# A change to a kernel

A Trainium2 kernel in Tile. Each change is traced through the code before it is run; then its result is given, and at the end why.

## The inputs

From the reference program:

~~~python
D_MODEL = 1024
BATCH = 1
SEQ = 256
DEPTH = 1
CHUNK = 64
Q_BLOCK = 128
HEAD_DIM = 64
D_MIX = D_MODEL
SB_HEADS = 8
SB_WIDTH = SB_HEADS * HEAD_DIM
RW_WIDTH = D_MIX - SB_WIDTH
RW_HEADS = RW_WIDTH // HEAD_DIM
DECAY_LORA = 64
AAA_LORA = 64
GATE_LORA = 128
RW_PROJ = 3 * RW_WIDTH + DECAY_LORA + AAA_LORA + GATE_LORA
PROJ_WIDTH = 3 * SB_WIDTH + RW_PROJ
D_FF = 2816
FFN_HALF = 0.5
RMS_EPS = 1e-6
LNX_EPS = 64e-5
GRID_W = 64
CTX_LEN = 256
EPS = 1e-6
N_HEADS = 8
HEAD_DIM_2 = D_MODEL // 16
QK_W = N_HEADS * 2 * HEAD_DIM_2
V_W = N_HEADS * 2 * HEAD_DIM_2
ATTN_SCALE = HEAD_DIM_2 ** -0.5
ROT_FREQS = HEAD_DIM_2 // 4
ROPE_BASE = 10000.0
LAMBDA_STD = 0.1
F_GROUPS = 4
F_GROUP_DIM = D_MODEL // 8
F_W = F_GROUPS * F_GROUP_DIM
Q_OFF = 0
K_OFF = Q_OFF + QK_W
V_OFF = K_OFF + QK_W
F_OFF = V_OFF + V_W
GA_OFF = F_OFF + F_W
GF_OFF = GA_OFF + D_MODEL
PROJ_W = GF_OFF + D_MODEL
N_GROUPS = 4
EXPERTS_PER_GROUP = 4
N_EXPERTS = N_GROUPS * EXPERTS_PER_GROUP
def setup_inputs(seed=0):
    out = dict(first_inputs(seed))
    for name, value in second_inputs(seed + 1).items():
        if name != "x":
            out[name + "_2"] = value
    return out
def setup_inputs(seed=0):
    import zlib
    import numpy as np
    out = dict(_drawn_inputs(seed))
    spreads = {}
    factors = {'sb_q_norm': 3.624,
     'sb_k_norm': 3.914,
     'rw_w2': 5.597,
     'rw_a0': 3.681,
     'rw_k_k': 4.615,
     'rw_k_a': 3.308,
     'rw_ln_w': 3.91,
     'rw_ln_b': 8.0,
     'norm_ffn2': 3.319,
     'b_mod_2': 3.524,
     'norm1_g_2': 8.0,
     'norm2_g_2': 6.545,
     'lam_q1_2': 64.0,
     'lam_k1_2': 64.0,
     'lam_q2_2': 5.192,
     'lam_k2_2': 4.702,
     'subln_g_2': 8.0,
     'b_router_group_2': 8.0,
     'b_router_expert_2': 8.0,
     'final_g_2': 8.106}
    for name, (base, spread) in spreads.items():
        noise = np.random.default_rng([zlib.crc32(name.encode()), seed]).standard_normal(out[name].shape)
        drawn = base * np.exp(spread * noise) if base else spread * noise
        out[name] = __import__('jax').numpy.asarray(drawn.astype(out[name].dtype))
    for name, factor in factors.items():
        out[name] = (out[name] * factor).astype(out[name].dtype)
    return out
~~~

## The kernel

This version passes the check below. Parts that the changes do not touch are left out, as marked.

~~~python
import itertools
import math
from contextlib import ExitStack
import numpy as np
import concourse.bass as bass
import concourse.tile as tile
from concourse import mybir
F32 = mybir.dt.float32
F32R = mybir.dt.float32r
I32 = mybir.dt.int32
AF = mybir.ActivationFunctionType
OP = mybir.AluOpType
AX = mybir.AxisListType
PSUM = bass.MemoryType.PSUM
T, D, FF = 256, 1024, 2816
EPS = 1e-6
KAP = math.exp(-0.5)
BIG = 1024.0
# ... lines 19 to 27 left out
def constants():
# ... lines 29 to 40 left out
    hs = np.zeros((128, 4, 8), np.float32)
# ... lines 42 to 64 left out
    for cc in (c1, c):
        off, parts, o = {}, [], 0
        for k, v in cc.items():
# ... lines 68 to 70 left out
            parts.append(v)
        out.append((np.ascontiguousarray(np.concatenate(parts, 1)), off))
    return out
(CST1, OFF1), (CST2, OFF2) = constants()
CFG = dict(
    w={"c": 21.4, "z": 6.45, "t": 3.54, "x": 0.93, "u": 0.77, "p": 1.74, "q": 5.56, "e": 7, "a": 3.58,
       "v": 0.58, "o": 2.14, "g": 16.23, "m0": 0.93, "m": 4.02, "ss": 1.8, "prep": 20, "nt": 27.85, "c2": 1.01,
       "od": 1.94, "gp": 8.5, "gb": 1.04, "vx": 0.63, "vu": 0.93, "ot": 2.37, "lo": 0.49, "lm": 1.64,
       "xv": 0.31, "tf": 3.04},
    hp=100, hot={"r": 100, "c": 50, "w": 100, "a": 50},
    nm=17, m1=4,
    order=("sssssssssssssssssssssssssssssssssrrssssPrrrrrrrsrrrrrVrrrrrrrrrrrvvvvvvvvvvvvrvrvrvrvGarvrvvrvarrvrr"
# ... lines 83 to 93 stand in the diff
    nc = tc.nc
    es = ExitStack()
    with es:
        try:
            _body(tc, nc, es, I, out, dbg or {}, stop, dict(CFG, **(R or {})))
        except Stop:
            pass
def _body(tc, nc, es, I, out, dbg, stop, R):
    pool = lambda name, bufs, **k: es.enter_context(tc.tile_pool(name=name, bufs=bufs, **k))
# ... lines 103 to 108 stand in the diff
    P = {"s": "", "tag": {"a": "s", "b": "s", "p": "r", "g": "r"}, "ps": 0, "n": 0, "n2": 0, "busy": False}
    gens, prio = {}, {}
    def phase(name):
        ph.close()
        P["pool"] = ph.enter_context(tc.tile_pool(name=name, bufs=1, reuse_waits="tile"))
        P["psum"] = ph.enter_context(tc.tile_pool(name="ps" + name, bufs=1, space=PSUM, reuse_waits="tile"))
# ... lines 115 to 121 stand in the diff
        return P["pool"].tile([128, w], dt, name=name, tag="k" + t, bufs=P["b"][t])
    def t4(name, dt=F32, tag=None):
        return alloc("4", 1024, name, dt, tag)
    def t2(name, dt=F32, tag=None):
        return alloc("2", 512, name, dt, tag)
    def t1(name, dt=F32, tag=None):
        return alloc("1", 256, name, dt, tag)
    def sm(name, w=16):
        assert w <= 32
        return alloc("m", 32, name, F32, None)[:, :w]
    def pa(name):
        t = pp.tile([128, 512], F32, name=name, tag="A", bufs=4)
        return t
    def pc(name, t):
        t = P["psum"].tile([128, 1024], F32, name=name, tag=t, bufs=1)
        return t
    def grab(keep=0):
        while len(P["free"]) <= keep:
            yield True
        return P["free"].pop()
    def pc2(name, t=None):
        if t is None:
            P["n2"] += 1
            t = "CD"[P["n2"] % 2]
        if P["pairs"]:
            t = pc(name, t)
            return [t[:, 0:512], t[:, 512:1024]]
        return [P["psum"].tile([128, 512], F32, name=name, tag=f"{t}{n}", bufs=1) for n in range(2)]
    def start(key, g, off=None):
        gens[key], prio[key] = g, None if off is None else tc.cur_priority + off
    def step(key, n=None):
        s0, p0 = P["s"], tc.cur_priority
        P["s"] = key
        if prio[key] is not None:
            tc.cur_priority = prio[key]
        run(gens[key], n)
        P["s"] = s0
        if prio[key] is not None:
            prio[key] = tc.cur_priority
            tc.cur_priority = p0
    def f32(ap):
        return ap.bitcast(F32)
    def dump(name, ap):
        if name in dbg:
            nc.gpsimd.dma_start(dbg[name], ap)
    def tables(name):
        tc.keep_in_program_order(ACT.preload_act_table_set(name + "_and_others"))
    def mark(name):
        if stop == name:
            raise Stop()
    mm = PE.matmul
    def mm3(o, l, r, first, last):
# ... lines 174 to 199 stand in the diff
            low = lambda: (sub or DVE).tensor_tensor(lo, r, f32(hi), op=OP.subtract)
            if not later:
                low()
        return hi, lo, low
    def picker(hl_, n):
        per = 1024 // n
        def w(k):
            s_ = slice(n * (k % per), n * (k % per) + n)
            return hl_[k // per][0][:, s_], hl_[k // per][1][:, s_]
        return w
    def chunk(src, nk, n):
        raw = load(src, nk, n)
        return picker([split_w(raw, i) for i in range(nk * n // 1024)], n)
    def cols(w, c0, n, k0=0, nk=8):
        return chunk(w[k0 * 128:(k0 + nk) * 128, c0:c0 + n], nk, n)
    def fm256(w, c0, h, l, nk=8, wk=None, ps=None):
        wk = wk() if wk else cols(w, c0, 256, 0, nk)
        ps = pa("pj") if ps is None else ps
        for f in range(2):
            for k in range(nk):
                wh, wl = wk(k)
                s_ = slice(128 * f, 128 * f + 128)
                mm3(ps[:, 256 * f:256 * f + 256], (wh[:, s_], wl[:, s_]), (h(k), l(k)), k == 0, k == nk - 1)
        return ps
    def fm256_steps(w, c0, h, l):
        while P["busy"]:
            yield True
        P["busy"] = True
        wk = cols(w, c0, 256)
        ps = pa("pj")
        for f in range(2):
            for k in range(8):
                wh, wl = wk(k)
# ... lines 233 to 238 left out
    def proj_tm_steps(w, c0, h, l, ps):
        for kh in range(2):
# ... lines 241 to 243 left out
            wk = cols(w, c0, 512, 4 * kh, 4)
            for k in range(4):
                K = 4 * kh + k
                wh, wl = wk(k)
# ... lines 248 to 286 left out
    def proj_tm(w, c0, h, l, ps, pre=None):
        for kh in range(2):
            wk = pre[kh]() if pre else cols(w, c0, 512, 4 * kh, 4)
# ... lines 290 to 305 left out
    def down256(w, j, lh, ps, first, last, by_block=False):
        wk = chunk(w[256 * j:256 * j + 256, :], 2, 1024)
        if by_block:
            last3(wk, lambda f, b: lh(f, b), ps, first, last)
            return
        for f, b in [(f, b) for f in range(2) for b in range(len(ps))]:
            wh, wl = wk(f)
            hh, ll = lh(f, b)
            for n in range(2):
                s_ = slice(512 * n, 512 * n + 512)
                mm(ps[b][n], hh, wh[:, s_], start=first and f == 0, stop=False)
                mm(ps[b][n], hh, wl[:, s_], start=False, stop=False)
            for n in range(2):
                s_ = slice(512 * n, 512 * n + 512)
                mm(ps[b][n], ll, wh[:, s_], start=False, stop=last and f == 1)
    def yield_value(g):
        while True:
            try:
                next(g)
            except StopIteration as e:
                return e.value
    def run(g, n=None):
        k = 0
        while n is None or k < n:
            try:
                next(g)
            except StopIteration:
                return False
            k += 1
        return True
    c1 = cp.tile([128, CST1.shape[1]], F32, name="c1")
    vec = cp.tile([128, NV], F32, name="vec")
    C = lambda k: c1[:, OFF1[k][0]:OFF1[k][0] + OFF1[k][1]]
    V = lambda k, i=0, n=1: vec[:, VEC[k][0] + i:VEC[k][0] + i + n]
# ... lines 340 to 346 left out
    ones = cp.tile([128, 128], F32, name="ones")
    POOL.memset(ones, 1.0)
    ident = cp.tile([128, 128], F32, name="ident")
    POOL.affine_select(out=ident, in_=ones, pattern=[[1, 128]], compare_op=OP.is_equal, fill=0.0, base=0,
                       channel_multiplier=-1)
    H = [cp.tile([128, 1024], F32R, name=f"H{i}") for i in range(4)]
# ... lines 353 to 357 left out
    tt = DVE.tensor_tensor
    top, bot = slice(0, 64), slice(64, 128)
    halves = (top, bot)
    def rsqrt(o, ss, scale, eps, n):
        ms = sm("ms", n)
        DVE.tensor_scalar(ms, ss, scale, eps, op0=OP.mult, op1=OP.add)
# ... lines 364 to 371 left out
    def normed(xs, name):
        res, rss = [], []
        for b in range(2):
            xn, rs = t4(name), sm("rs", 1)
            mean_square(rs, xs[b], xn)
            res.append(xn)
            rss.append(rs)
        for b in range(2):
            for n in range(2):
                s_ = slice(512 * n, 512 * n + 512)
                DVE.tensor_scalar(res[b][:, s_], xs[b][:, s_], rss[b], None, op0=OP.mult)
        return res
    def hl(name, tag=None):
# ... lines 385 to 393 left out
    def trans_split(xn, sc, bias, name, tag=None):
# ... lines 395 to 410 left out
    def split2(dh, dl, src):
        ACT.activation(dh, src, AF.Copy)
        tt(dl, src, f32(dh), op=OP.subtract)
    def lead(xs, src, nk, n, sc, bias=None, evac=None, fk=0):
        h, l = hl("", "H")
        xn, rs = [t4("xn") for _ in range(2)], [sm("rs", 1) for _ in range(2)]
# ... lines 417 to 429 left out
        with tc.manual_schedule(engines={mybir.EngineType.Activation, mybir.EngineType.DVE, mybir.EngineType.Pool}):
            if evac is None:
                silu_c()
            raw, raw1 = load(src[0], nk, n, 2 if evac is None else 1), load(src[1], nk, n)
# ... lines 434 to 474 left out
    def swiglu(xs, g, wg, wu, wd, pre=None):
# ... lines 476 to 478 left out
        else:
            xn = normed(xs, "xn")
# ... lines 481 to 483 left out
        acc = [pc2("acc") for _ in range(2)]
        nch = FF // 256
        pend = None
        def down(j, hT, order=False):
            s_ = lambda f, b: slice(256 * f + 128 * b, 256 * f + 128 * b + 128)
            down256(wd, j, lambda f, b: (hT[0][:, s_(f, b)], hT[1][:, s_(f, b)]), acc, j == 0, j == nch - 1, order)
        for j in range(nch):
            if j == 2 and c1dma:
                c1dma()
            pg = fm256(wg, 256 * j, h, l, 8, w0)
            pu = fm256(wu, 256 * j, h, l, 8, w1)
            w0 = w1 = None
            hp = t2("hp")
            hT = (t2("hTh", F32R), t2("hTl", F32R))
            ACT.activation(hp, pg, AF.Silu)
            tt(hp, hp, pu, op=OP.mult)
            split2(hT[0], hT[1], hp)
            if pend:
                down(*pend)
            pend = (j, hT)
            yield
        down(*pend, True)
        def add(b, n):
            o = xs[b][:, 512 * n:512 * n + 512]
            DVE.scalar_tensor_tensor(o, acc[b][n], 0.5, o, op0=OP.mult, op1=OP.add)
        M["evac"] = add
        yield
    SC = cp.tile([128, 8, 32], F32, name="SC")
    def silu_c():
        POOL.memset(SC, 0.0)
# ... lines 514 to 519 stand in the diff
        nc.sync.dma_start(t, bass.AP(tensor=I["brow"].tensor, offset=I["brow"].offset + 2048 * (c - 1),
                                     ap=[[512, 4], [0, 32], [1, 512]]))
# ... lines 522 to 527 stand in the diff
        for n in range(2):
            mm(pg, onesr[q], hl_[n][q], start=n == 0, stop=n == 1, tile_position=(32 * j, 0))
        return pg
    w2i = I["w_in_2"]
    col = lambda t: (lambda k: t[:, k:k + 1])
    def modv(name, v, r, norm=None):
        t = cp.tile([128, 8], F32, name=name)
        src = modF[:, v // 2, :, 2 * (v % 2):2 * (v % 2) + 2, r].rearrange("p b j -> p j b")
        tv = t.rearrange("p (j b) -> p j b", j=2)
        if norm is None:
            DVE.tensor_copy(tv, src)
        else:
            DVE.tensor_scalar(tv, src, 1.0, None, op0=OP.add)
            tt(t, t, V(norm, 0, 8), op=OP.mult)
        mods[name] = t
    mod_src = lambda c, k: I["w_mod_2"][128 * k:128 * k + 128, 2048 * c:2048 * c + 2048]
    loaded, todo = {}, [(c, k) for c in range(3) for k in range(8)]
    def mod_load():
        c, k = todo.pop(0)
        loaded[c, k] = [t4("wm") for _ in range(2)]
        for n in range(2):
            nc.sync.dma_start(loaded[c, k][n], mod_src(c, k)[:, 1024 * n:1024 * n + 1024])
    def modulation():
        mrs = [cp.tile([128, 512], F32, name=f"modr{i}") for i in range(2)]
        for c in range(3):
            mr = mrs[c % 2]
            for kh in range(2):
                ps = pa("modp")
                for k in range(4 * kh, 4 * kh + 4):
                    wm = loaded.pop((c, k), None)
                    if wm is None:
                        todo.remove((c, k))
                        raw = st.tile([128, 2048], F32, name="raw", tag="raw", bufs=R["raw"])
# ... lines 561 to 571 left out
            pt = pa("modt")
# ... lines 573 to 620 left out
        ps = [pa("vcp") for _ in range(2)]
# ... lines 622 to 628 left out
    pre = lead(x, [I[n][:, 0:256] for n in ("ffn1_gate", "ffn1_up")], 8, 256, gain("n1"), fk=2)
    for i, _ in enumerate(swiglu(x, gain("n1"), I["ffn1_gate"], I["ffn1_up"], I["ffn1_down"], pre)):
# ... lines 631 to 656 left out
        return psq[c] if c in psq else (yield from fm256_steps(win, c, M["hT"], M["lT"]))
    def proj4(c0, mu0, name, xo=None):
        xo = xo or t4(name)
# ... lines 660 to 664 left out
    def rwkv():
        hT, lT = M["hT"], M["lT"]
# ... lines 667 to 670 left out
        ps = yield from win256(3072)
# ... lines 672 to 680 left out
        for dst, lh, rh, bias in ((sw, w2a[0:64], tw[0:64], "w0"), (av, w2a[64:128], xW[64:128, 0:256], "a0")):
            for jj in range(2):
# ... lines 683 to 691 left out
                yield wait("lo")
# ... lines 693 to 709 left out
        DVE.tensor_tensor_scan(cs, E1, sw, 0.0, op0=OP.mult, op1=OP.add)
        tt(sw, cs, sw, op=OP.subtract)
# ... lines 712 to 717 left out
        tt(kk, kk, sq, op=OP.mult)
# ... lines 719 to 724 left out
        tt(kf, kf, xK, op=OP.mult)
        tt(av, kk, av, op=OP.mult)
# ... lines 727 to 776 left out
        X = t2("X")
# ... lines 778 to 790 left out
        ps = pa("zp")
# ... lines 792 to 795 left out
        ps = pa("tp")
# ... lines 797 to 799 left out
        tt(T2, Tm, ps, op=OP.add)
# ... lines 801 to 808 left out
        pz, pt = pa("zp"), pa("tp")
# ... lines 810 to 832 left out
        XV = []
# ... lines 834 to 914 left out
            DVE.scalar_tensor_tensor(kf[:, s], xR[:, s], V("rk", j), kf[:, s], op0=OP.mult, op1=OP.mult)
# ... lines 916 to 1009 left out
        hT, lT = M["hT"], M["lT"]
# ... lines 1011 to 1024 left out
        sqs = []
# ... lines 1026 to 1107 left out
    def rows_tm(w, h, l, ps, js=range(4)):
# ... lines 1109 to 1127 left out
        acc = M["acc"] = [None, None]
# ... lines 1129 to 1164 left out
        for _ in range(R["nm"]):
# ... lines 1166 to 1169 left out
    with tc.manual_schedule(engines={mybir.EngineType.PE}):
# ... lines 1171 to 1174 left out
    acc = M["acc"]
# ... lines 1176 to 1182 left out
    for i, _ in enumerate(swiglu(x, lambda k: V("n2", k), I["ffn2_gate"], I["ffn2_up"], I["ffn2_down"])):
# ... lines 1184 to 1199 left out
    DVE.tensor_reduce(l2, lpp, axis=AX.X, op=OP.add)
# ... lines 1201 to 1203 left out
    DVE.tensor_scalar(nl, nl, LAM_INIT, None, op0=OP.subtract)
    ps = pa("nlp")
# ... lines 1206 to 1221 left out
        tt(o, o, t, op=OP.add)
# ... lines 1223 to 1255 left out
    gk, gq = qk_proj(1024, KlT, 1.0, w0), qk_proj(0, QT, 0.125)
    gv = v_proj()
# ... lines 1258 to 1294 left out
        def back(h, qb, a, rc):
            if h % 4 == 0:
                if qb == 0:
                    pav["t"] = pc2("pav", "C")
                pav[qb] = pav["t"][qb]
            pt = pa("aT")
            for kb in range(4):
                PE.transpose(pt[:, 128 * kb:128 * kb + 128], a[:, 128 * kb:128 * kb + 128], ident)
            aT = t2("aT")
            ACT.activation(aT, pt, AF.Copy)
            hv = slice(128 * (h % 4), 128 * (h % 4) + 128)
            for kb in range(4):
                mm(pav[qb][:, hv], aT[:, 128 * kb:128 * kb + 128], vsrc(kb, h), start=kb == 0, stop=kb == 3)
            o = heads[qb][:, 128 * h:128 * h + 128]
            DVE.tensor_scalar(o, pav[qb][:, hv], rc[:, 0:1], None, op0=OP.mult)
            ACT.activation(sq8, o, AF.Square, accum_out=ss8[qb][:, h:h + 1])
# ... lines 1311 to 1328 left out
        prev = None
# ... lines 1330 to 1351 left out
    def fourier():
# ... lines 1353 to 1357 left out
        for b in range(2):
            for gg in range(2):
                ps = pa("fft")
                for g in range(2):
                    G = 2 * gg + g
# ... lines 1363 to 1366 left out
        for gg in range(2):
            ps = pa("fft2")
            for g in range(2):
                G = 2 * gg + g
# ... lines 1371 to 1392 left out
    sc2, sh2 = mods["sc2"], mods["sh2"]
# ... lines 1394 to 1400 left out
        tt(shw, wr, b8(sh2), op=OP.mult)
        DVE.tensor_reduce(shs, shw.rearrange("p k n -> p n k"), axis=AX.X, op=OP.add)
        tt(wr, wr, b8(sc2), op=OP.mult)
        ps = pa("rbp")
# ... lines 1405 to 1419 left out
    run(gf_)
    g1b, g2b, sc2b = t4("gb"), K4[3], K4[0]
    part = lambda t, n: t[:, 512 * n:512 * n + 512]
    for n in range(2):
        ACT.activation(part(g1b, n), mod_bcast(mhl[0], n), AF.Copy)
        ACT.activation(part(g2b, n), mod_bcast(mhl[1], 2 + n), AF.Copy)
        DVE.scalar_tensor_tensor(part(sc2b, n), mod_bcast(mhl[1], n), 1.0, part(n2b, n), op0=OP.add, op1=OP.mult)
    aTh, aTl = (lambda k, n=n: aT_[k // 4][n][:, 256 * (k % 4):256 * (k % 4) + 256] for n in range(2))
    yh, yl = hl("y2")
    for i in range(4):
        pA = fm256(I["w_attn_out_2"], 256 * i, aTh, aTl)
        s_ = slice(512 * (i % 2), 512 * (i % 2) + 512)
        ya = t2("ya")
        gated(ya, sga[i // 2][:, s_], pA)
        tt(ya, ya, yF[i // 2][:, s_], op=OP.add)
        for f in range(2):
            k, yf = 2 * i + f, ya[:, 256 * f:256 * f + 256]
            ACT.activation(yh(k), yf, AF.Copy, scale=0.5)
            DVE.scalar_tensor_tensor(yl(k), yf, 0.5, f32(yh(k)), op0=OP.mult, op1=OP.subtract)
    acc = [pc2("acc") for _ in range(2)]
    rows_tm(I["w_out_2"], yh, yl, acc)
    route = tc.manual_schedule(engines={mybir.EngineType.DVE, mybir.EngineType.Activation})
    route.__enter__()
    for b in range(2):
        for n in range(2):
            s_ = slice(512 * n, 512 * n + 512)
            t = t2("mixt")
# ... lines 1447 to 1460 stand in the diff
            ps = pa("trp")
            for k in range(4):
                o = 512 * kh + 128 * k
                PE.transpose(ps[:, 128 * k:128 * k + 128], x[b][:, o:o + 128], ident)
            t = t2("xT")
            if b:
                DVE.tensor_copy(t, ps)
            else:
                ACT.activation(t, ps, AF.Copy)
            xT.append(t)
        xTs.append(xT)
        sq, rs = t4("sq"), sm("rs", 1)
        mean_square(rs, x[b], sq)
        rss.append(rs)
        sqs.append(sq)
    for b in range(2):
# ... lines 1477 to 1608 stand in the diff
        av = a.rearrange("p (b n) -> p b n", b=2)
# ... lines 1610 to 1647 stand in the diff
    pt_(ex, gl, b4(gm), op=OP.subtract)
    ACT.activation(ed, ed, AF.Exp)
    wg = fold(ex, "wg", OP.add)
    den = sm("den", 2)
    POOL.tensor_scalar(den, dd, 1.0, None, op0=OP.add)
    pt_(den, den, wg, op=OP.mult)
    DVE.reciprocal(den, den)
    pt_(dd, dd, den, op=OP.mult)
    gates, g2_ = s3("gates"), s3("g2")
# ... lines 1657 to 1746 stand in the diff
        mean_square(rs[b], moe[b], sq)
        for n in range(2):
            o, m, f = part(xn[b], n), part(moe[b], n), part(fg, n)
            if b and n:
                DVE.scalar_tensor_tensor(o, m, rs[b], f, op0=OP.mult, op1=OP.mult)
            else:
                tt(o, m, f, op=OP.mult)
                if n:
                    DVE.tensor_scalar(o, o, rs[b], None, op0=OP.mult)
                else:
                    ACT.activation(o, o, AF.Copy, scale=rs[b])
            (nc.sync if n else nc.scalar).dma_start(out[0, 128 * b:128 * b + 128, 512 * n:512 * n + 512], o)
def arrays_of(inputs):
    a = {k: np.ascontiguousarray(np.asarray(v)) for k, v in inputs.items()}
    f = lambda v: v.reshape(-1, 128).T
    src = dict(n1=a["norm_ffn1"], nm=a["norm_mix"], n2=a["norm_ffn2"], g1n=a["norm1_g_2"], g2n=a["norm2_g_2"],
               sbq=np.concatenate([a["sb_q_norm"][0]] * 2), sbk=np.concatenate([a["sb_k_norm"][0]] * 2),
               sbo=a["sb_out_norm"], mu=a["rw_mu"], w0=a["rw_w0"], a0=a["rw_a0"], kk=a["rw_k_k"],
               ka=a["rw_k_a"], rk=a["rw_r_k"], c=a["c_2"], cc=a["c_ctx_2"], subln=a["subln_g_2"])
    src["bm"] = a["b_mod_2"].reshape(3, 4, 4, 128).transpose(0, 2, 1, 3)
    d = {"vecs": np.ascontiguousarray(np.concatenate([f(src[k].reshape(-1)) for k in VEC], 1)),
# ... lines 1768 to 1772 left out
    for k in ("ffn1_gate", "ffn1_up", "ffn1_down", "w_in", "rw_w2", "rw_a2", "rw_g2", "w_out", "ffn2_gate",
              "ffn2_up", "ffn2_down", "w_mod_2", "w_in_2", "w_attn_out_2", "w_four_out_2", "w_out_2",
              "w_router_group_2", "w_router_expert_2", "w_exp_gate_2", "w_exp_up_2", "w_exp_down_2"):
# ... lines 1776 to 1796 left out
~~~

## The check

Each version is built for the chip and then run in the instruction-level simulator with its race detector on. The run must end, and the outputs must be finite and agree with the reference within bounds. A version can fail by a data race, a semaphore race, a deadlock, NaN or inf, wrong values, a read of memory that it has not written, or a refusal by the build. The simulator fills memory that was never written with NaN and refuses most reads of bytes that still belong to an earlier tile. Tile gives a tile its slot at its first write; tiles of one tag take their slots in the order in which the code first writes them, while other ready work may be reordered; a deadlock over slots is found when the kernel is built. The race detector takes semaphore waits and drains, with what follows from them, as order. Queue order serves between TensorE's matmuls and transposes, except in the row-tile case below; on another engine it does not order a compute instruction's write after an earlier compute instruction's read, whatever the distance. It also counts as data races, when nothing orders them, two engines on one PSUM bank and 32-partition quadrant, reads included; two matmuls from different row tiles of one tiling mode into one bank and quadrant; and two Pool instructions in which different Q7 cores both read or both write the same 16 partitions, the cores being counted from each operand's start partition. A wait on an engine's compute instruction covers its earlier compute instructions. Most reads of SBUF or PSUM bytes last written under another tensor's name are refused, padding included.

## Change 1, to the kernel above

~~~diff
--- before.py
+++ after.py
@@ -83,11 +83,11 @@
            "rrrrrabbrrrrrrrbmCWrrrrmmaammabbbamaababbabrrmmambbrrarrmmarrbrampmbbpppaambmpppppaabbcwwwwbmwwwwbmw"
            "wwwmmmmccwwwwrrmmcccwwCwWmmcrrccccrrmccrrrrrcmmcmmccrgggrmmrrrmcrrccccrrgrrccrrcmrrrrcmcgwrrcGcrrrcr"
            "ccrcrcgrmccrcccgccccwwccccccccccccwwwwwwwwwwwwwwwwwww"),
-    raw=4, hi=3, fp=1, f0=(1, 0), mi=13, ri=5, hn=(9, 11), gk=(1, 4), pk=(0, 1, 2), re=(1, 1),
+    raw=4, hi=3, fp=1, f0=(1, 0), mi=13, ri=5, hn=(9, 11),
     ffn={"4": 16, "2": 11, "1": 2, "m": 12},
     mid={"r4": 9, "r2": 6, "r1": 7, "rm": 16, "v4": 3, "s4": 6, "sm": 6, "gm": 4, "m2": 2, "mm": 2, "pm": 4, "cm": 4, "c1": 2},
     blk={"4": 15, "2": 14, "1": 8, "m": 25},
-    moe={"4": 8, "o4": 1, "2": 5, "1": 2, "m": 30, "raw": 5, "hl": 1})
+    moe={"4": 4, "xe": 2, "oh": 2, "2": 5, "h": 4, "1": 3, "m": 30, "raw": 8}, ovp=3)
 class Stop(Exception):
     pass
 def body(tc, I, out, dbg=None, stop=None, R=None):
@@ -103,6 +103,9 @@
     cp = pool("cst", 1)
     st = pool("stage", 1)
     pp = pool("psum", 1, space=PSUM)
+    hs = ExitStack()
+    es.enter_context(hs)
+    split = hs.enter_context(tc.tile_pool(name="split", bufs=1, reuse_waits="tile"))
     ph = ExitStack()
     es.enter_context(ph)
     PE, ACT, DVE, POOL = nc.tensor, nc.scalar, nc.vector, nc.gpsimd
@@ -115,7 +118,7 @@
         P["pairs"] = name == "mid"
         P["b"] = R[name]
         return P["pool"]
-    def alloc(kind, w, name, dt, tag):
+    def alloc(kind, w, name, dt, tag=None):
         t = (P["tag"].get(P["s"], P["s"]) if tag is None else tag) + kind
         if t not in P["b"]:
             t = kind
@@ -174,26 +177,28 @@
         mm(o, l[0], r[0], start=first, stop=False)
         mm(o, l[0], r[1], start=False, stop=False)
         mm(o, l[1], r[0], start=False, stop=last)
-    nraw, nsplit = [0], [0]
-    def load(src, nk, n, parts=1):
+    nraw = [0]
+    def raw_tile():
         raw2 = P["b"].get("raw", 0)
         if raw2 and nraw[0] % (R["raw"] + raw2) >= R["raw"]:
             raw = P["pool"].tile([128, 2048], F32, name="rawb", tag="rawb", bufs=raw2)
         else:
             raw = st.tile([128, 2048], F32, name="raw", tag="raw", bufs=R["raw"])
         nraw[0] += 1
+        return raw
+    def load_rows(src, k):
+        raw = raw_tile()
+        nc.sync.dma_start(raw, src.rearrange("(p k) n -> p (k n)", k=k))
+        return raw
+    def load(src, nk, n, parts=1):
+        raw = raw_tile()
         rv, sv = raw[:, :nk * n].rearrange("p (k n) -> p k n", k=nk), src.rearrange("(k p) n -> p k n", p=128)
         m = nk // parts
         for i in range(parts):
             nc.sync.dma_start(rv[:, m * i:m * i + m], sv[:, m * i:m * i + m])
         return raw
     def split_w(raw, i, sub=None, later=False):
-        more = P["b"].get("hl", 0)
-        if more and nsplit[0] % (R["hi"] + more) >= R["hi"]:
-            hi, lo = (P["pool"].tile([128, 1024], F32R, name=n, tag=n + "b", bufs=more) for n in ("hi", "lo"))
-        else:
-            hi, lo = (st.tile([128, 1024], F32R, name=n, tag=n, bufs=R["hi"]) for n in ("hi", "lo"))
-        nsplit[0] += 1
+        hi, lo = (split.tile([128, 1024], F32R, name=n, tag=n, bufs=R["hi"]) for n in ("hi", "lo"))
         r = raw[:, 1024 * i:1024 * i + 1024]
         with tc.high_priority(R["hp"] if P["ps"] else 1):
             ACT.activation(hi, r, AF.Copy)
@@ -514,6 +519,7 @@
         for r, nm in ((0, "c"), (1, "cc")):
             ACT.activation(SC[:, :, r], V(nm, 0, 8), AF.Silu)
     modF = cp.tile([128, 3, 4, 4, 2], F32, name="modF")
+    sh2p = cp.tile([128, 8], F32, name="sh2p")
     mrow, mods, M = {}, {}, {}
     def mod_split(c):
         t = t2("brow")
@@ -522,6 +528,11 @@
         tt(t, t, mrow[c], op=OP.add)
         h_, l_ = t2("mh", F32R), t2("ml", F32R)
         split2(h_, l_, t)
+        if c == 1:
+            pt = pa("shp")
+            for j in range(4):
+                PE.transpose(pt[:, 128 * j:128 * j + 128], t[:, j:512:4], ident)
+            DVE.tensor_copy(sh2p.rearrange("p (h j) -> p j h", h=2), pt.rearrange("p (j n) -> p j n", j=4)[:, :, 64:128:32])
         return h_, l_
     def mod_bcast(hl_, j):
         pg, q = pa("gbp"), slice(32 * j, 32 * j + 1)
@@ -1447,14 +1458,16 @@
             tt(t, acc[b][n], g1b[:, s_], op=OP.mult)
             tt(x[b][:, s_], x[b][:, s_], t, op=OP.add)
         dump(f"x4_{b}", x[b])
+    ph.close()
+    hs.close()
     mp = phase("moe")
     L = mp.tile([128, 2, 20], F32, name="L", tag="L", bufs=1)
     pl, pt, lg = pa("lgp"), pa("lgt"), t2("lg")
-    xTs, rss, sqs, xnh, xnl = [], [], [], [], []
+    xTs, rss, sqs = [], [], []
+    xnh, xnl = H[0:2], H[2:4]
     ltr = t1("ltr", F32R)
     DVE.tensor_copy(ltr[:, 0:128], C("lt"))
     DVE.tensor_copy(ltr[:, 128:256], ones)
-    selr = mp.tile([128, 8], F32R, name="selr", tag="selr", bufs=1).rearrange("p (b n) -> p b n", b=2)
     for b in range(2):
         xT = []
         for kh in range(2):
@@ -1477,132 +1490,63 @@
         s_ = slice(128 * b, 128 * b + 128)
         for k in range(8):
             mm(pl[0:20, s_], wr[:, k, :], xTs[b][k // 4][:, 128 * (k % 4):128 * (k % 4) + 128], start=k == 0, stop=k == 7)
+    rows4 = lambda t: t.rearrange("p (h q j) -> p h j q", h=2, j=4)
+    tiles4 = lambda t: t.rearrange("p (h j q) -> p h j q", h=2, j=4)
     for b in range(2):
-        DVE.scalar_tensor_tensor(sqs[b], x[b], rss[b], sc2b, op0=OP.mult, op1=OP.mult)
-        h_, l_ = t4("xnh", F32R), t4("xnl", F32R)
-        xnh.append(h_)
-        xnl.append(l_)
-    xn_lo = lambda b: tt(xnl[b], sqs[b], f32(xnh[b]), op=OP.subtract)
+        for h in range(2):
+            DVE.scalar_tensor_tensor(tiles4(sqs[b])[:, h], rows4(x[b])[:, h], rss[b], rows4(sc2b)[:, h], op0=OP.mult,
+                                     op1=OP.mult)
     ACT.activation(xnh[0], sqs[0], AF.Copy)
     ACT.activation(lg[0:20, 0:256], pl[0:20, 0:256], AF.Copy)
     ACT.activation(xnh[1], sqs[1], AF.Copy)
     for b in range(2):
+        POOL.tensor_tensor(xnl[b], sqs[b], f32(xnh[b]), op=OP.subtract)
+    for b in range(2):
         PE.transpose(pt[:, 32 * b:32 * b + 20], lg[0:20, 128 * b:128 * b + 128], ident[0:20, 0:20])
     for b in range(2):
         DVE.scalar_tensor_tensor(L[:, b], pt[:, 32 * b:32 * b + 20], rss[b], rbias, op0=OP.mult, op1=OP.add)
-    def expert(e, gate, xh, xl, yacc, first, last, pre=None):
-        pg, pu = pa("pg"), pa("pu")
-        for w, ps in ((I["w_exp_gate_2"], pg), (I["w_exp_up_2"], pu)):
-            for kh in range(2):
-                wk = pre or cols(w[e], 0, 512, 4 * kh, 4)
-                pre = None
-                for k in range(4):
-                    K = 4 * kh + k
-                    wh, wl = wk(k)
-                    mm(ps, xh(K), wh, start=K == 0, stop=False)
-                    mm(ps, xh(K), wl, start=False, stop=False)
-                    mm(ps, xl(K), wh, start=False, stop=K == 7)
-            if ps is pg:
-                hp = t2("hp")
-                ACT.activation(hp, pg, AF.Silu)
-            yield
-        DVE.scalar_tensor_tensor(hp, pu, gate, hp, op0=OP.mult, op1=OP.mult)
-        yield
-        pt = pa("eT")
-        for f in range(4):
-            PE.transpose(pt[:, 128 * f:128 * f + 128], hp[:, 128 * f:128 * f + 128], ident)
-        hh, hl_ = t2("hTh", F32R), t2("hTl", F32R)
-        split2(hh, hl_, pt)
-        yield
-        for j in range(2):
-            s_ = lambda f: slice(128 * (2 * j + f), 128 * (2 * j + f) + 128)
-            down256(I["w_exp_down_2"][e], j, lambda f, b: (hh[:, s_(f)], hl_[:, s_(f)]), [yacc],
-                    first and j == 0, last and j == 1, last)
-        yield
-    def pipeline(gens, begun=False, between=None):
-        prev = out = None
-        for g, after in gens:
-            if not begun:
-                run(g, 1)
-            if out:
-                out()
-                out = None
-            if prev:
-                run(prev[0], 1)
-            run(g, 1 if begun else 2)
-            begun = False
-            if prev:
-                run(prev[0])
-                if prev[1]:
-                    out = prev[1]()
-            prev = (g, after)
-        run(prev[0])
-        if out:
-            out()
-        if between:
-            between()
-        prev[1]()()
-    def scatter(yacc, back, first):
-        yf, yh_, yl_ = t4("yf"), t4("yh", F32R), t4("yl", F32R)
-        for n in range(2):
-            s_ = slice(512 * n, 512 * n + 512)
-            tt(yf[:, s_], yacc[n], g2b[:, s_], op=OP.mult)
-            ACT.activation(yh_[:, s_], yf[:, s_], AF.Copy)
-            tt(yl_[:, s_], yf[:, s_], f32(yh_[:, s_]), op=OP.subtract)
-        def add():
-            for b in range(2):
-                for n in range(2):
-                    s_ = slice(512 * n, 512 * n + 512)
-                    ps = pa("scat")
-                    mm(ps, back[:, 128 * b:128 * b + 128], yh_[:, s_], start=True, stop=False)
-                    mm(ps, back[:, 128 * b:128 * b + 128], yl_[:, s_], start=False, stop=True)
-                    tt(moe[b][:, s_], (x if first else moe)[b][:, s_], ps, op=OP.add)
-        return add
-    def group_experts(pre):
-        for g in range(4):
-            yacc = pc2("yacc")
-            s_ = slice(128 * g, 128 * g + 128)
-            for e in range(4):
-                xh, xl = (lambda k, s_=s_: xk(xgh, k)[:, s_]), (lambda k, s_=s_: xk(xgl, k)[:, s_])
-                after = (lambda g=g, yacc=yacc: scatter(yacc, ohT[:, 256 * g:256 * g + 256], g == 0)) if e == 3 else None
-                yield expert(4 * g + e, gsl[:, 4 * g + e:4 * g + e + 1], xh, xl, yacc, e == 0, e == 3, pre), after
-                pre = None
     def s3(name, n=4):
         return sm(name, 2 * n).rearrange("p (b n) -> p b n", b=2)
     b4 = lambda t, n=4: t[:, :, None].to_broadcast([128, 2, n])
+    g4 = lambda t: t[:, :, :, None].to_broadcast([128, 2, 4, 4])
+    e4 = lambda t: t[:, :, None, :].to_broadcast([128, 2, 4, 4])
+    big = lambda name, dt=F32: mp.tile([128, 2, 16], dt, name=name, tag=name, bufs=1)
+    by4 = lambda t: t.rearrange("p b (g e) -> p b g e", g=4)
     w4 = C("w4")[:, None, :].to_broadcast([128, 2, 4])
-    def max_steps(v, name, one=None):
+    def largest(v, name):
         m, e, r = sm(name + "m", 2), s3(name), sm(name + "r", 2)
         DVE.tensor_reduce(m, v, axis=AX.X, op=OP.max)
-        yield
         tt(e, v, b4(m), op=OP.is_equal)
-        yield
         tt(e, e, w4, op=OP.mult)
-        yield
         DVE.tensor_reduce(r, e, axis=AX.X, op=OP.max)
-        yield
-        one = e if one is None else one
-        tt(one, e, b4(r), op=OP.is_equal)
-        yield
-        return m, one
-    gl, le = L[:, :, 0:4], L[:, :, 4:20].rearrange("p b (g e) -> p b g e", g=4)
-    gm = yield_value(max_steps(gl, "sel", selr))[0]
-    sel = f32(selr)
+        tt(e, e, b4(r), op=OP.is_equal)
+        return m, e
+    gl, le = L[:, :, 0:4], by4(L[:, :, 4:20])
+    gm, sel = largest(gl, "sel")
+    lsel = big("lsel")
+    tt(by4(lsel), le, g4(sel), op=OP.mult)
+    ls = by4(lsel)
+    tt(ls[:, :, 0:2], ls[:, :, 0:2], ls[:, :, 2:4], op=OP.add)
+    leg, msk, e12 = s3("leg"), s3("msk"), s3("e12")
+    tt(leg, ls[:, :, 0], ls[:, :, 1], op=OP.add)
+    m1, e1_ = largest(leg, "e1")
+    DVE.scalar_tensor_tensor(msk, e1_, -3e38, leg, op0=OP.mult, op1=OP.add)
+    m2, e2_ = largest(msk, "e2")
+    tt(e12, e1_, e2_, op=OP.add)
+    m16 = big("m16", F32R)
+    tt(by4(m16), g4(sel), e4(e12), op=OP.mult)
     pr = pa("rank")
-    mm(pr[:, 0:4], ltr[:, 0:128], selr[:, 0, :], start=True, stop=True)
-    mm(pr[:, 4:8], ltr[:, 0:128], selr[:, 1, :], start=True, stop=False)
-    mm(pr[:, 4:8], ltr[:, 128:256], selr[:, 0, :], start=False, stop=True)
-    xn_lo(0)
-    iota4 = C("iota")[:, None, :].to_broadcast([128, 4, 128])
-    oh = []
-    for b in range(2):
-        t = t2("oh", F32R)
-        tt(t.rearrange("p (g s) -> p g s", g=4), iota4, pr[:, 4 * b:4 * b + 4, None].to_broadcast([128, 4, 128]),
-           op=OP.is_equal)
-        oh.append(t)
-    xn_lo(1)
-    pr8 = s3("pr8")
-    DVE.tensor_copy(pr8, pr[:, 0:8].rearrange("p (b n) -> p b n", b=2))
+    mm(pr[:, 0:16], ltr[:, 0:128], m16[:, 0, :], start=True, stop=True)
+    mm(pr[:, 16:32], ltr[:, 0:128], m16[:, 1, :], start=True, stop=False)
+    mm(pr[:, 16:32], ltr[:, 128:256], m16[:, 0, :], start=False, stop=True)
+    oh = [alloc("oh", 1024, "oh", F32R, "") for _ in range(2)]
+    for e0, n in ((0, 4), (4, 12)):
+        for b in range(2):
+            tt(oh[b].rearrange("p (e s) -> p e s", e=16)[:, e0:e0 + n],
+               C("iota")[:, None, 0:64].to_broadcast([128, n, 64]),
+               pr[:, 16 * b + e0:16 * b + e0 + n, None].to_broadcast([128, n, 64]), op=OP.is_equal)
+    pr16 = big("pr16")
+    DVE.tensor_copy(pr16, pr[:, 0:32].rearrange("p (b n) -> p b n", b=2))
     pt_ = POOL.tensor_tensor
     def fold(v, name, op, n=2):
         a, r = sm(name + "a", 4), sm(name + "f", 2)
@@ -1610,38 +1554,6 @@
         pt_(av, v[:, :, 0:2], v[:, :, 2:4], op=op)
         pt_(r[:, :, None], av[:, :, 0:1], av[:, :, 1:2], op=op)
         return r
-    lsel = mp.tile([128, 2, 4, 4], F32, name="lsel", tag="lsel", bufs=1)
-    pt_(lsel, le, sel[:, :, :, None].to_broadcast([128, 2, 4, 4]), op=OP.mult)
-    pt_(lsel[:, :, 0:2], lsel[:, :, 0:2], lsel[:, :, 2:4], op=OP.add)
-    leg = s3("leg")
-    pt_(leg, lsel[:, :, 0], lsel[:, :, 1], op=OP.add)
-    pk = {}
-    def picks():
-        for v, name in ((leg, "e1"), (None, "e2")):
-            if v is None:
-                v = s3("msk")
-                DVE.scalar_tensor_tensor(v, pk["e1"][1], -3e38, leg, op0=OP.mult, op1=OP.add)
-                yield
-            pk[name] = yield from max_steps(v, name)
-    picking = picks()
-    raw = load(I["w_exp_gate_2"][0][0:512], 4, 512)
-    pre = []
-    xgh = [t4("xgh", F32R) for _ in range(4)]
-    xgl = H
-    xk = lambda t, k: t[k // 2][:, 512 * (k % 2):512 * (k % 2) + 512]
-    for k in range(8):
-        ps = pa("gat")
-        s_ = slice(128 * k, 128 * k + 128)
-        for b in range(2):
-            mm(ps, xnh[b][:, s_], oh[b], start=b == 0, stop=False)
-            mm(ps, xnl[b][:, s_], oh[b], start=False, stop=b == 1)
-        ACT.activation(xk(xgh, k), ps, AF.Identity, bias=sh2[:, k:k + 1])
-        DVE.scalar_tensor_tensor(xk(xgl, k), ps, sh2[:, k:k + 1], f32(xk(xgh, k)), op0=OP.add, op1=OP.subtract)
-        run(picking, 2 if k in R["pk"] else 1)
-        if k in R["gk"]:
-            pre.append(split_w(raw, len(pre)))
-    run(picking)
-    (m1, e1_), (m2, e2_) = pk["e1"], pk["e2"]
     ed = sm("ed", 10)
     ex, dd = ed[:, 0:8].rearrange("p (b n) -> p b n", b=2), ed[:, 8:10]
     pt_(dd, m2, m1, op=OP.subtract)
@@ -1657,90 +1569,169 @@
     pt_(gates, e1_, b4(den), op=OP.mult)
     pt_(g2_, e2_, b4(dd), op=OP.mult)
     pt_(gates, gates, g2_, op=OP.add)
-    ghl = mp.tile([128, 2, 8], F32R, name="ghl", tag="ghl", bufs=1)
-    POOL.tensor_copy(ghl[:, :, 0:4], gates)
-    pt_(ghl[:, :, 4:8], gates, f32(ghl[:, :, 0:4]), op=OP.subtract)
-    rk = s3("rk")
-    pt_(rk, pr8, sel, op=OP.mult)
-    slot = fold(rk, "slot", OP.add)
-    pre = picker(pre, 512)
-    gsl = sm("gsl", 16)
-    experts = group_experts(pre)
-    e0 = next(experts)
-    run(e0[0], R["re"][0])
-    route.__exit__(None, None, None)
-    run(e0[0], R["re"][1])
-    pgs = pa("gsl")
-    for g in range(4):
-        for b in range(2):
-            mm(pgs[:, 8 * g:8 * g + 8], oh[b][:, 128 * g:128 * g + 128], ghl[:, b, :], start=b == 0, stop=b == 1)
-    pgv, gv = pgs[:, 0:32].rearrange("p (g n) -> p g n", n=8), gsl.rearrange("p (g n) -> p g n", n=4)
-    DVE.tensor_copy(gv, pgv[:, :, 0:4])
-    tt(gv, gv, pgv[:, :, 4:8], op=OP.add)
-    ohT = t4("ohT", F32R, "o")
-    for gg in range(2):
-        pt = pa("oht")
-        for g in range(2):
-            for b in range(2):
-                G = 2 * gg + g
-                PE.transpose(pt[:, 256 * g + 128 * b:256 * g + 128 * b + 128], f32(oh[b][:, 128 * G:128 * G + 128]), ident)
-        DVE.tensor_copy(ohT[:, 512 * gg:512 * gg + 512], pt)
-    ov = sm("ov", 2)
-    POOL.tensor_scalar(ov, slot, 128.0 - BIG, None, op0=OP.is_ge)
-    po = pa("ovp")
-    for b in range(2):
-        mm(po[0:1, 0:1], ov[:, b:b + 1], ones[:, 0:1], start=b == 0, stop=b == 1)
-    novi = mp.tile([1, 1], I32, name="novi", tag="novi", bufs=1)
-    DVE.tensor_copy(novi, po[0:1, 0:1])
-    g16 = mp.tile([128, 2, 4, 4], F32, name="g16", tag="g16", bufs=1)
-    pt_(g16, sel[:, :, :, None].to_broadcast([128, 2, 4, 4]), gates[:, :, None, :].to_broadcast([128, 2, 4, 4]), op=OP.mult)
-    slot2 = mp.tile([128, 2], F32, name="slot2", tag="slot2", bufs=1)
-    POOL.tensor_scalar(slot2, slot, -128.0, None, op0=OP.add)
+    ghl = mp.tile([128, 2, 2, 4], F32R, name="ghl", tag="ghl", bufs=1)
+    POOL.tensor_copy(ghl[:, :, 0], gates)
+    pt_(ghl[:, :, 1], gates, f32(ghl[:, :, 0]), op=OP.subtract)
+    gov, ov, ovs = big("gov"), big("ov"), sm("ovs", 2)
+    POOL.tensor_scalar(ov, pr16, 64.0 - BIG, None, op0=OP.is_ge)
+    pt_(by4(ov), by4(ov), g4(sel), op=OP.mult)
+    pt_(by4(ov), by4(ov), e4(e12), op=OP.mult)
+    pt_(by4(gov), by4(ov), e4(gates), op=OP.mult)
     moe, fg = K4[0:2], K4[2]
     nc.gpsimd.dma_start(fg, bass.AP(tensor=I["final_g_2"].tensor, offset=I["final_g_2"].offset, ap=[[0, 128], [1, D]]))
+    gsl = sm("gsl", 8)
+    novi = mp.tile([1, 1], I32, name="novi", tag="novi", bufs=1)
+    xe, hps, yaccs, hTs, backs = {}, {}, {}, {}, {}
+    experts = (I["w_exp_gate_2"], I["w_exp_up_2"], I["w_exp_down_2"])
+    def gather(p):
+        t = xe[p] = alloc("xe", 1024, "xe", F32, "")
+        for h in range(2):
+            ps = pa("gat")
+            for j in range(4):
+                o, s_ = ps[:, 128 * j:128 * j + 128], slice(512 * h + 128 * j, 512 * h + 128 * j + 128)
+                for b in range(2):
+                    r = oh[b][:, 128 * p:128 * p + 128]
+                    mm(o, xnh[b][:, s_], r, start=b == 0, stop=False)
+                    mm(o, xnl[b][:, s_], r, start=False, stop=b == 1)
+            v = lambda a: a.rearrange("p (j n) -> p j n", j=4)
+            tt(v(t[:, 512 * h:512 * h + 512]), v(ps), sh2p[:, 4 * h:4 * h + 4, None].to_broadcast([128, 4, 128]), op=OP.add)
+    def places():
+        ps = pa("gsl")
+        for p in range(8):
+            o = ps[:, 4 * p:4 * p + 4].rearrange("p (h i) -> p h i", h=2)
+            for b in range(2):
+                mm(o, oh[b][:, 128 * p:128 * p + 128], ghl[:, b, :, 2 * (p % 2):2 * (p % 2) + 2], start=b == 0, stop=b == 1)
+        v = ps[:, 0:32].rearrange("p (q h i) -> p q h i", h=2, i=2)
+        for u, s_ in enumerate(halves):
+            DVE.tensor_copy(gsl[s_], v[s_, :, 0, u])
+            tt(gsl[s_], gsl[s_], v[s_, :, 1, u], op=OP.add)
+        DVE.tensor_reduce(ovs, ov, axis=AX.X, op=OP.add)
+        po = pa("ovp")
+        for b in range(2):
+            mm(po[0:1, 0:1], ovs[:, b:b + 1], ones[:, 0:1], start=b == 0, stop=b == 1)
+        DVE.tensor_copy(novi, po[0:1, 0:1])
+    def back(p):
+        t = backs[p] = t1("back", F32R)
+        ps = pa("oht")
+        for b in range(2):
+            PE.transpose(ps[:, 128 * b:128 * b + 128], f32(oh[b][:, 128 * p:128 * p + 128]), ident)
+        DVE.tensor_copy(t, ps[:, 0:256])
+    def pair_mm(o, l, r, first, last):
+        for u in range(2):
+            mm(o[halves[u]], l[:, 64 * u:64 * u + 64], r[u], start=first, stop=last, tile_position=(0, 64 * u))
+    def product(p, w, ps):
+        for h in range(2):
+            raw = [load_rows(w[2 * p + u][512 * h:512 * h + 512], 4) for u in range(2)]
+            for j in range(4):
+                k = 4 * h + j
+                pair_mm(ps, xe[p][:, 128 * k:128 * k + 128], [r[:, 512 * j:512 * j + 512] for r in raw], k == 0, k == 7)
+    def gate(p):
+        ps = pa("pg")
+        product(p, experts[0], ps)
+        hps[p] = alloc("h", 512, "hp", F32, "")
+        ACT.activation(hps[p], ps, AF.Silu)
+    def up(p):
+        ps = pa("pu")
+        product(p, experts[1], ps)
+        DVE.scalar_tensor_tensor(hps[p], ps, gsl[:, p:p + 1], hps[p], op0=OP.mult, op1=OP.mult)
+    def hidden_T(hp, t):
+        ps = pa("eT")
+        for f in range(4):
+            o = 256 * (f // 2) + f % 2
+            PE.transpose(ps[:, 128 * f:128 * f + 128], hp[:, o:256 * (f // 2) + 256:2], ident)
+        ACT.activation(t, ps, AF.Copy)
+        return t
+    def down(p):
+        yaccs[p] = pc2("yacc")
+        for j in range(2):
+            raw = [load_rows(experts[2][2 * p + u][256 * j:256 * j + 256], 2) for u in range(2)]
+            for i in range(2):
+                f = 2 * j + i
+                for n in range(2):
+                    o = 1024 * i + 512 * n
+                    pair_mm(yaccs[p][n], hTs[p][:, 128 * f:128 * f + 128], [r[:, o:o + 512] for r in raw], f == 0, f == 3)
+    def scatter(p):
+        yf, yh_, yl_ = t4("yf"), t4("yh", F32R), t4("yl", F32R)
+        for n in range(2):
+            s_ = slice(512 * n, 512 * n + 512)
+            tt(yf[:, s_], yaccs[p][n], g2b[:, s_], op=OP.mult)
+            ACT.activation(yh_[:, s_], yf[:, s_], AF.Copy)
+            tt(yl_[:, s_], yf[:, s_], f32(yh_[:, s_]), op=OP.subtract)
+        def add():
+            for b in range(2):
+                for n in range(2):
+                    s_, r = slice(512 * n, 512 * n + 512), backs[p][:, 128 * b:128 * b + 128]
+                    ps = pa("scat")
+                    mm(ps, r, yh_[:, s_], start=True, stop=False)
+                    mm(ps, r, yl_[:, s_], start=False, stop=True)
+                    tt(moe[b][:, s_], (moe if p else x)[b][:, s_], ps, op=OP.add)
+        return add
     def overflow():
-        nov = nc.values_load(novi, min_val=0, max_val=128)
+        nov = nc.values_load(novi, min_val=0, max_val=512)
         with tc.If(nov > 0):
-            oo = []
+            xo = []
             for b in range(2):
-                t = t2("oh", F32R)
-                DVE.tensor_scalar(t[:, 0:128], C("iota"), slot2[:, b:b + 1], None, op0=OP.is_equal)
-                oo.append(t)
-            back = t2("ohT", F32R)
-            pt = pa("oht")
+                t, xT = t4("yf"), t4("xo")
+                tt(t, f32(xnh[b]), f32(xnl[b]), op=OP.add)
+                for k in range(8):
+                    ps = pa("gat")
+                    PE.transpose(ps[:, 0:128], t[:, 128 * k:128 * k + 128], ident)
+                    DVE.tensor_scalar(xT[:, 128 * k:128 * k + 128], ps[:, 0:128], sh2p[:, k:k + 1], None, op0=OP.add)
+                xo.append(xT)
+            acc = [pc2("yacc") for _ in range(2)]
+            for e in range(16):
+                hp = [t2("hp") for _ in range(2)]
+                for w in range(2):
+                    ps = [pa("pg") for _ in range(2)]
+                    for h in range(2):
+                        raw = load_rows(experts[w][e][512 * h:512 * h + 512], 4)
+                        for j in range(4):
+                            k = 4 * h + j
+                            for b in range(2):
+                                mm(ps[b], xo[b][:, 128 * k:128 * k + 128], raw[:, 512 * j:512 * j + 512], start=k == 0,
+                                   stop=k == 7)
+                    for b in range(2):
+                        if w:
+                            DVE.scalar_tensor_tensor(hp[b], ps[b], gov[:, b, e:e + 1], hp[b], op0=OP.mult, op1=OP.mult)
+                        else:
+                            ACT.activation(hp[b], ps[b], AF.Silu)
+                hT = [hidden_T(t, t2("hT")) for t in hp]
+                for j in range(2):
+                    raw = load_rows(experts[2][e][256 * j:256 * j + 256], 2)
+                    for i in range(2):
+                        f = 2 * j + i
+                        for b in range(2):
+                            for n in range(2):
+                                o = 1024 * i + 512 * n
+                                mm(acc[b][n], hT[b][:, 128 * f:128 * f + 128], raw[:, o:o + 512], start=e == 0 and f == 0,
+                                   stop=e == 15 and f == 3)
             for b in range(2):
-                PE.transpose(pt[:, 128 * b:128 * b + 128], f32(oo[b][:, 0:128]), ident)
-            DVE.tensor_copy(back[:, 0:256], pt[:, 0:256])
-            pgs = pa("gsl")
-            for b in range(2):
-                mm(pgs[:, 0:16], f32(oo[b][:, 0:128]), g16[:, b].rearrange("p g e -> p (g e)"), start=b == 0, stop=b == 1)
-            go = sm("gsl", 16)
-            DVE.tensor_copy(go, pgs[:, 0:16])
-            xo = normed(x, "xn")
-            xoh, xol = [], []
-            for b in range(2):
-                h_, l_ = t4("xnh", F32R), t4("xnl", F32R)
-                ACT.activation(h_, xo[b], AF.Copy)
-                tt(l_, xo[b], f32(h_), op=OP.subtract)
-                xoh.append(h_)
-                xol.append(l_)
-            xeh, xel = t4("xgh", F32R), t4("xgl", F32R)
-            for k in range(8):
-                ps = pa("gat")
-                s_ = slice(128 * k, 128 * k + 128)
-                for b in range(2):
-                    mm(ps[:, 0:128], xoh[b][:, s_], oo[b][:, 0:128], start=b == 0, stop=False)
-                    mm(ps[:, 0:128], xol[b][:, s_], oo[b][:, 0:128], start=False, stop=b == 1)
-                t = t2("gt_")[:, 0:128]
-                DVE.tensor_scalar(t, ps[:, 0:128], sc2[:, k:k + 1], sh2[:, k:k + 1], op0=OP.mult, op1=OP.add)
-                ACT.activation(xeh[:, s_], t, AF.Copy)
-                tt(xel[:, s_], t, f32(xeh[:, s_]), op=OP.subtract)
-            yacc = pc2("yacc")
-            add = lambda: scatter(yacc, back, False)
-            pipeline([(expert(e, go[:, e:e + 1], lambda k: xeh[:, 128 * k:128 * k + 128],
-                              lambda k: xel[:, 128 * k:128 * k + 128], yacc, e == 0, e == 15), add if e == 15 else None)
-                      for e in range(16)])
-    pipeline(itertools.chain([e0], experts), True, overflow)
+                for n in range(2):
+                    s_, t = slice(512 * n, 512 * n + 512), t2("hp")
+                    tt(t, acc[b][n], g2b[:, s_], op=OP.mult)
+                    tt(moe[b][:, s_], moe[b][:, s_], t, op=OP.add)
+    gather(0)
+    route.__exit__(None, None, None)
+    with tc.manual_schedule(engines={mybir.EngineType.PE}):
+        add = None
+        for p in range(8):
+            gate(p)
+            if p:
+                down(p - 1)
+                add = scatter(p - 1)
+            else:
+                places()
+            up(p)
+            if p < 7:
+                gather(p + 1)
+            back(p)
+            if add:
+                add()
+            if p == R["ovp"]:
+                overflow()
+            hTs[p] = hidden_T(hps[p], alloc("h", 512, "hT", F32, ""))
+        down(7)
+        scatter(7)()
     part = lambda t, n: t[:, 512 * n:512 * n + 512]
     xn, sq, rs = [t4("xn") for _ in range(2)], t4("sq"), [sm("rs", 1) for _ in range(2)]
     for b in range(2):
~~~

### Trace

1. The hunks in order.
 - CFG: `moe` tags become 4:4, xe:2, oh:2, 2:5, h:4, 1:3, m:30, raw:8; `gk`, `pk`, `re` go; `ovp=3` is added.
 - A pool `split` lies between `pp` and `ph`; `hi`/`lo` move into it; `raw_tile` and `load_rows` are new.
 - `mod_split` gains four transposes and writes `sh2p`.
 - `ph.close(); hs.close()` precede `phase("moe")`; `xnh`, `xnl` become `H[0:2]`, `H[2:4]`; `sqs` takes a permuted layout.
 - Routing becomes per expert: `m16`, `pr16`, `oh` with 16 x 64 slots, `ghl` [128,2,2,4], `ov`, `gov`.
 - The expert pipeline becomes eight pairs with column-tiled fp32 matmuls; overflow recomputes every expert densely.

2. Space. The new moe phase holds 16+8+8+10+8+3+3.75+64 = 120.75 KiB. The old one held 32+4+10+2+3.75+40+8 = 99.75 KiB beside 24 KiB of `hi`/`lo` in `st`, together 123.75 KiB. `split` is now closed before moe, so the sum falls by 3 KiB. The small tiles (`lsel`, `m16`, `pr16`, `gov`, `ov`) are 128 bytes each, `ghl` 64, `sh2p` 32. Earlier phases hold the same 24 KiB in `split`. Closing `ph` before `hs` is stack order, and the second close inside `phase` finds an empty stack.

3. Feature permutation. `load_rows(..., 4)` puts row 512h+4q+j on partition q, columns 512j onward. `rows4` reads x at 512h+4q+j and `tiles4` writes it at 512h+128j+q. A gather of block k=4h+j therefore has feature 512h+4q+j on partition q, which matches `raw[:, 512*j:...]`. `sc2b` is read through `rows4` as well. The router still uses unpermuted `xTs` and `wr`.

4. Does `sh2p` hold sh2 in that layout? For c=1 the 2048 values are two vectors, and `mod_bcast(mhl[0], n)` for n=0,1 takes g1 from rows 0 and 32. Rows 64 and 96 hold the next vector, consistent with `modF` indexed by `v // 2` and `v % 2`. The transpose of `t[:, j:512:4]` gives out[q, part] = t[part, 4q+j]; columns `64:128:32` are h=0,1; the destination is index 4h+j. The shapes are both [128,4,2]. All 128 rows of t are written: the DMA pattern `[[512,4],[0,32],[1,512]]` covers them, and the add spans `mrow[c]` in full. The four transposes fill one 2 KiB bank. The call site of `mod_split` is left out.

5. Routing. `m16` is sel x e12. `pr[:,0:16]` is one group, and `pr[:,16:32]` starts with a clear and then adds the first block's totals. The first group is finished, and a clear drops bits, not data. Since the overflow test is `64.0 - BIG`, a chosen token carries rank minus 1024, and `iota[0:64]` matches ranks 0 to 63. An unchosen token carries a rank of at least 0 and matches none. In `ov` the comparison is true for unchosen ones, but the products with `sel` and `e12` remove them. Each `tt` on `oh` has one PSUM input, as the Trainium skill's PSUM page requires; the Pool instructions read `pr16`, a copy in SBUF.

6. `places`. For p=3 the experts are 6 and 7, group 1, local indices 2 and 3; the slice `2*(p%2)` is 2:4. Out columns 4p..4p+3 are (h,i). The top half takes i=0 and the bottom i=1, so `gsl[slot,p]` is the right gate, high plus low part. The last pair, p=7, writes columns 28:32. Empty slots get 0 and their Silu input is sh2, finite.

7. `pair_mm`. Do two column tiles in one bank race or clear each other? Both use row tile 0, K=128, M=64, with outputs at partitions 0-63 and 64-127. The PSUM page makes the clear per bank x quadrants written, so u=1's start leaves quadrants 0 and 1 alone. Different column tiles may share a bank. Both operands are plain F32 (`xe`, `hT`, raw), so no F32R/F32 mix occurs, and the tile positions (0,0) and (0,64) equal the output starts.

8. Down product. `load_rows(...,2)` puts row 256j+2q+i on partition q. `hidden_T` takes `hp[:, 256j+i : 256j+256 : 2]`, exactly 128 columns, into block f=2j+i. The last block, f=3, starts at 257 and ends at 511. It matches.

9. Slots. Tag h: hp0=0, hT0=1, hp1=2, hT1=3, hp2=0; hp0 was last read by `hidden_T` at p=0. Tag xe: gather(2) follows up(1) and replaces xe[0], which up(0) finished with. Tag 1: ltr, back0, back1, back2; at most two backs live. Tag 4: sqs 0,1; scatter(0) takes 2,3,0; scatter(1) takes 1,2,3 after add(0) has read yh and yl. Tag 2: four `xT` and `lg` are five. Each pair product holds two of twelve raws. Tag m: roughly thirty small tiles, and `gsl` is written late, so little follows it before its last read at up(7).

10. PE order under the manual schedule, p=0: gate, places, up, gather(1), back, hidden_T. p=1: gate, down(0), up, gather(2), back, add(0). hT0 is made before down(0). yacc alternates between D and C, and the scatter reads precede a reuse two trips later. For p=7 no gather is issued; down(7) and the last scatter follow. No wait points forward. Before that, DVE and ACT in the route block wait on Pool for `den` and `ed`, whose inputs are all earlier DVE results.

11. Aliases. `moe[0]` is K4[0], formerly `sc2b`; its last read is the `sqs` product, ahead of add(0) in code, and Tile orders the write after it. At p=0 the add reads x, later moe, so moe is never read unwritten. H keeps its own name and is fully written by the ACT and Pool splits.

12. Overflow at p=3, after add(2): moe exists. yaccs[2] has been consumed, so `acc` may take both C and D. tag 4 takes yf, xo, yf, xo: four slots, both xo live and nothing further. tag A needs two `pg`, then `eT`, of four. `gov` masks to overflowed pairs only, so adding all 16 experts counts none twice. `acc` starts at e=0,f=0 and stops at e=15,f=3. `novi` is at most 512, the bound given. hps[3], xe[4] and backs[3] live across the block and are not in its rotations, apart from raws. The `If` now stands inside a PE manual schedule. No printed line shows a conflict; the builder's handling is not visible.

13. Weighing. No access without a writer, no bank conflict, no forward wait and no layout mismatch was found. The riskiest new access is the paired matmul into one bank, closed by `tile_position=(0, 64 * u)` with `o[halves[u]]`. What remains is the branch inside the manual schedule and the unseen `mod_split` call. The forecast is a pass.

Verdict before the run: it passes the check (chance of passing: 77 in 100).

### Result

The version passed the check. It also gave the right result on a Trainium2 chip.

## Why change 1 passed

A near version deadlocked:

~~~text
DeadlockException: Deadlock detected!
Tile hp_9681 (needed by I-9622, BassTileConditionalBlock from kernel.py::1672) is waiting for a slot of tag 'k2' of pool 'moe' (bufs=5); only 1 of that tag's slots is held (by hp_9487), but this control-flow block can't start until as many are free as its body uses.
If the tiles on a line above must be live at the same time, raise bufs= for their tag or give some of them another tag.
  line 1785, in kernel: with _tile.TileContext(nc) as tc:
~~~

From that version to this one:

~~~diff
--- before.py
+++ after.py
@@ -88,5 +88,5 @@
     mid={"r4": 9, "r2": 6, "r1": 7, "rm": 16, "v4": 3, "s4": 6, "sm": 6, "gm": 4, "m2": 2, "mm": 2, "pm": 4, "cm": 4, "c1": 2},
     blk={"4": 15, "2": 14, "1": 8, "m": 25},
-    moe={"4": 4, "xe": 2, "oh": 2, "2": 5, "1": 3, "m": 30, "raw": 9}, ovp=3)
+    moe={"4": 4, "xe": 2, "oh": 2, "2": 5, "h": 4, "1": 3, "m": 30, "raw": 8}, ovp=3)
 class Stop(Exception):
     pass
@@ -1629,5 +1629,5 @@
         ps = pa("pg")
         product(p, experts[0], ps)
-        hps[p] = t2("hp")
+        hps[p] = alloc("h", 512, "hp", F32, "")
         ACT.activation(hps[p], ps, AF.Silu)
     def up(p):
@@ -1635,10 +1635,9 @@
         product(p, experts[1], ps)
         DVE.scalar_tensor_tensor(hps[p], ps, gsl[:, p:p + 1], hps[p], op0=OP.mult, op1=OP.mult)
-    def hidden_T(hp):
+    def hidden_T(hp, t):
         ps = pa("eT")
         for f in range(4):
             o = 256 * (f // 2) + f % 2
             PE.transpose(ps[:, 128 * f:128 * f + 128], hp[:, o:256 * (f // 2) + 256:2], ident)
-        t = t2("hT")
         ACT.activation(t, ps, AF.Copy)
         return t
@@ -1697,5 +1696,5 @@
                         else:
                             ACT.activation(hp[b], ps[b], AF.Silu)
-                hT = [hidden_T(t) for t in hp]
+                hT = [hidden_T(t, t2("hT")) for t in hp]
                 for j in range(2):
                     raw = load_rows(experts[2][e][256 * j:256 * j + 256], 2)
@@ -1731,5 +1730,5 @@
             if p == R["ovp"]:
                 overflow()
-            hTs[p] = hidden_T(hps[p])
+            hTs[p] = hidden_T(hps[p], alloc("h", 512, "hT", F32, ""))
         down(7)
         scatter(7)()
~~~

The easiest place to break is `overflow()`, called at p=3 between `gate(p)`/`up(p)` and `hidden_T(hps[p], ...)`. `hps[3]` is written before the `tc.If` and read after it, so it holds its slot across the block.

The body takes `t2("hp")` twice and `t2("hT")` twice for each of 16 experts, plus four final `t2("hp")`: 68 tiles over five slots. The message gives the rule: the control-flow block cannot start until as many slots are free as its body uses. In the near version `hps[p] = t2("hp")` took one of the five `k2` slots. The message shows one held, by hp_9487 (likely `hps[3]`), and the block still waiting, so the body must want all five. The holder's last reader follows the block in the PE manual schedule, so neither can move.

Here `hps[p] = alloc("h", 512, "hp", F32, "")` resolves to tag `h` with four slots. `hTs[p]` uses the same tag, while the overflow body keeps `t2`. At the block no tile that is read later holds a `2` slot: `xT` and `lg` are finished. Of the other tiles that cross it, `xe[4]`, `backs[3]`, `oh` and `gsl` have tags the body does not use. Raw bufs drop from 9 to 8, so the total stays 120.75 KiB.

The trace in hindsight. Step 12 decided it: "`hps[3]`, `xe[4]` and `backs[3]` live across the block and are not in its rotations". It did not state the block rule as the message puts it for tag `k2`, that the block can't start until as many of that tag's slots are free as its body uses, and step 13 ranked the paired matmul as the riskiest place instead.

Step 6 is false at "their Silu input is sh2": sh2 is the gathered input of an empty slot, and Silu gets its product with the gate weights. The zero gate still removes it.

Step 9's "roughly thirty small tiles" rests on left-out code; printed `sm` calls before the expert loop give 22. Step 5 rests on left-out constants. Step 10 is false at "whose inputs are all earlier DVE results": `den` is made on Pool from `dd`, a part of `ed` after the ACT `Exp`, and from `wg`, which Pool folds from `ex`. Those too are earlier in the code, so no wait points forward.

The result settles the build of the `If` inside the PE manual schedule and the `mod_split` call. Whether the overflow branch was taken is not shown.

To carry over. When a Tile conditional block is placed between the write and the last read of a tile that its body does not use, check that the tile's tag is not one whose slots the block's body needs in full, since the block waits for those slots before it starts.
